# A change to a kernel

A Trainium2 kernel in raw Bass. Each change is traced through the code before it is run; then its result is given, and at the end why.

## The inputs

From the reference program:

~~~python
D_MODEL = 1024
BATCH = 1
SEQ = 256
DEPTH = 2
DEC_BATCH = 8
DEC_SEQ = 4
PAST_LEN = 2048
PAGE_SIZE = 128
D_MIX = D_MODEL
GROUP_W = D_MIX // 4
H_A = 4
HD_A = GROUP_W // H_A
CONV_W = 4
LRU_C = 8.0
H_B = 4
DK_B = GROUP_W // H_B
DV_B = GROUP_W // H_B
H_C = 4
DK_C = GROUP_W // H_C
DV_C = GROUP_W // H_C
H_D = 4
DK_D = GROUP_W // H_D
DV_D = GROUP_W // H_D
CHUNK = 64
ROPE_BASE = 10000.0
D_FF = 2816
N_EXPERTS = 8
TOP_K = 2
D_FF_EXPERT = 1408
N_DENSE = (DEPTH + 1) // 2
N_MOE = DEPTH // 2
ALPHA = (2.0 * DEPTH) ** 0.25
BETA = (8.0 * DEPTH) ** -0.25
LN_EPS = 1e-5
HEAD_EPS = 1e-6
NEG_BIG = -1e30
LB_FLOOR = 1e-30
PROJ_SIZES = (GROUP_W, GROUP_W,
              H_B * DK_B, H_B * DK_B, H_B * DV_B, H_B * DV_B, H_B, H_B,
              H_C * DK_C, H_C * DK_C, H_C * DV_C, H_C * DV_C,
              H_D * DK_D, H_D * DK_D, H_D * DV_D, H_D * DV_D)
D_IN = sum(PROJ_SIZES)
kernel_name = 'hybrid_rglru_mlstm_retnet_hgrn2_decode_step'
~~~

The reference program's inputs, by name, type and shape:

~~~text
x_prompt: float32 [1, 256, 1024]
x_sample: float32 [8, 4, 1024]
state_rglru_h: float32 [2, 8, 256]
state_rglru_conv: float32 [2, 8, 3, 256]
state_mlstm_C: float32 [2, 8, 4, 64, 64]
state_mlstm_n: float32 [2, 8, 4, 64]
state_mlstm_m: float32 [2, 8, 4]
state_ret_S: float32 [2, 8, 4, 64, 64]
state_hgrn_S: float32 [2, 8, 4, 64, 64]
w_in: float32 [2, 1024, 3592]
w_out: float32 [2, 1024, 1024]
ln_mix_g: float32 [2, 1024]
ln_mix_b: float32 [2, 1024]
ln_ffn_g: float32 [2, 1024]
ln_ffn_b: float32 [2, 1024]
conv_w: float32 [2, 4, 256]
conv_b: float32 [2, 256]
lru_wr: float32 [2, 4, 64, 64]
lru_br: float32 [2, 256]
lru_wi: float32 [2, 4, 64, 64]
lru_bi: float32 [2, 256]
lru_lambda: float32 [2, 256]
mlstm_bi: float32 [2, 4]
mlstm_bf: float32 [2, 4]
mlstm_norm_g: float32 [2, 256]
ret_norm_g: float32 [2, 256]
hgrn_lb: float32 [2, 256]
hgrn_norm_g: float32 [2, 256]
ffn_w1: float32 [1, 1024, 2816]
ffn_w3: float32 [1, 1024, 2816]
ffn_w2: float32 [1, 2816, 1024]
moe_router: float32 [1, 1024, 8]
moe_router_b: float32 [1, 8]
moe_w1: float32 [1, 8, 1024, 1408]
moe_w3: float32 [1, 8, 1024, 1408]
moe_w2: float32 [1, 8, 1408, 1024]
~~~

## The kernel

This version passes the check below. Parts that the changes do not touch are left out, as marked.

~~~python
from contextlib import ExitStack
import numpy as np
import concourse.bass as bass
from concourse import mybir
F32 = mybir.dt.float32
U32 = mybir.dt.uint32
ALU = mybir.AluOpType
ACT = mybir.ActivationFunctionType
AX_X = mybir.AxisListType.X
P = 128
D, KT = 1024, 8
SEQ, NB, DSEQ = 256, 8, 4
NS = NB * DSEQ
T = SEQ + NS
DEPTH, GW, NH, HD = 2, 256, 4, 64
# ... lines 16 to 18 left out
NPT = 28
XA, GA, QB, KB, VB, OB, QC, KC, VC, GC, QD, FD, ID, GD = range(0, NPT, 2)
# ... lines 21 to 27 left out
WS = SEQ + P + NS
LEVELS = (64, 32, 16, 8, 4, 2, 1)
NEG = -1e30
# ... lines 31 to 38 left out
SEVEN_GROUPS = ((0, 2), (2, 5), (5, 7))
CAP, NG, GT = 96, 3, 32
HALVES = slice(0, P), slice(P, T)
TH = T // 2
# ... lines 43 to 45 left out
NUP, KH, KD = 11, KT // 2, 11
HALF_OUT, HALF_DOWN = 6, 5
NCH = 4
CH, CO = D_FE // NCH, D // NCH
FT = D_FE // P
SLOT_AT = (((6, 0), (7, 0), (6, T)), ((6, P), (7, P), (7, T)), ((6, SEQ), (7, SEQ), (6, T + P)))
# ... lines 52 to 66 left out
                  ("router", KT * HR), ("router_bias", NE)):
    COLS[_name] = (sum(n for _, n in COLS.values()), _n)
# ... lines 69 to 75 stand in the diff
x_sum ln_mean_ps ln_sq ln_fold ln_var_ps ln_xc ln_sd ln_xn z_xc dve_chain
y_stored lgp_ps lgp_done logits_ps first_xe xtk_ps xtk_done flag_ready lg_ready xg_zeroed small_zeroed sel_done pos_ps count_ps places_done oh_ready oh_ps
# ... lines 78 to 81 left out
STEPS = {
    "gate_ps": "gates gif mcol mb",
    "gate_dv": "gsb lif abs rows mcol",
    "gate_ac": "exp ln rows mb",
    "lru_ps": "gates",
    "lru_dv": "conv decay om out gelu",
    "lru_ac": "tanh decay sqrt",
    "hg_ps": "L0 L1 L2 L3 L4 L5 L6 L7 L7s vt keys c0 c1 out states var rb",
# ... lines 90 to 96 stand in the diff
    "ml_dv": "qs w01 w23 keys y pstate states ctr vs rr n",
    "ml_ac": "e01 e23 vt sq sd",
    "th_ac": "ga2 ga GD GC OB",
    "mixed": "A D C B",
# ... lines 101 to 115 left out
def shape_tables():
    parts, where, at = [], {}, 0
    def put(name, a):
        nonlocal at
        a = np.asarray(a, np.float32)
        full = np.zeros((P,) + a.shape[1:], np.float32)
        full[:a.shape[0]] = a
        flat = full.reshape(P, -1)
        where[name] = (at, a.shape[0], a.shape[1:])
        parts.append(flat)
        at += flat.shape[1]
    r = np.arange(P)
    put("ident", np.eye(P))
    put("iota8", np.ones((P, 1)) * np.arange(NE)[None])
    put("groupsum", (r[:, None] % HR == np.arange(NE)[None]))
    put("slot0", np.ones((P, 1)) * (CAP * np.arange(NE))[None])
    put("ones", np.ones((P, P)))
    put("lnmean", np.full((P, P), 1.0 / D))
# ... lines 134 to 140 stand in the diff
    rows = r % HD % half
    put("cos", np.cos(ang.astype(np.float64))[rows])
    put("sin", np.sin(ang.astype(np.float64))[rows] * np.where(r % HD < half, -1.0, 1.0)[:, None])
    j = r[:, None]
    i_seq = np.arange(SEQ)[None]
# ... lines 146 to 152 stand in the diff
    w = np.zeros((P, 3, NH))
    w[:, 0] = np.exp(lg[None] * (SEQ - 1 - j))
    w[:, 1] = np.exp(lg[None] * (P - 1 - j))
    w[:, 2] = np.exp(lg[None] * (DSEQ - 1 - j % DSEQ))
    put("retkeyw", w * HD ** -0.5)
# ... lines 158 to 163 left out
        same = j // (2 * s) == r[None] // (2 * s)
# ... lines 165 to 175 left out
def decoder_kernel(nc, A, out, tab, where):
    with ExitStack() as ctx:
        def sb(name, shape):
            return ctx.enter_context(nc.sbuf_tensor(name, shape, F32))
        S = {n: ctx.enter_context(nc.semaphore(n)) for n in SEMAPHORES}
# ... lines 181 to 190 left out
        def ev(tile, l):
            panel = ORDER.index(tile - tile % 2)
            if panel in SEVEN:
                return seven_out(l, SEVEN.index(panel), 1)
            return S["in_ev"], N_IN * l + dense(2 * panel + tile % 2) + 1
# ... lines 196 to 213 left out
        UP = sb("up_slots", [P, 11, 2048])
        OV = sb("overlay", [P, 11264])
        TB = sb("tables", [P, tab.shape[1]])
# ... lines 217 to 223 stand in the diff
        SM = sb("small", [P, 600])
        LC = sb("layer_consts", [P, 16])
        PS = ctx.enter_context(nc.psum_tensor("ps", [P, 8, 512], F32))
        def tb(name):
            at, rows, shape = where[name]
            n = int(np.prod(shape))
            a = TB[0:rows, at:at + n]
            if len(shape) == 2:
                a = a.rearrange("p (a b) -> p a b", a=shape[0])
            return a
        def cut(buf, at, *shape):
            a = buf[:, at:at + int(np.prod(shape))]
            if len(shape) == 2:
                a = a.rearrange("p (a b) -> p a b", a=shape[0])
            if len(shape) == 3:
                a = a.rearrange("p (a b c) -> p a b c", a=shape[0], b=shape[1])
            if len(shape) == 4:
                a = a.rearrange("p (a b c d) -> p a b c d", a=shape[0], b=shape[1], c=shape[2])
            return a
# ... lines 243 to 246 left out
        ident = tb("ident")
        onesc = tb("ones")
        proj = cut(OV, 0, NPT, T)
        mixed = cut(OV, NPT * T, KT, T)
        ROWS = OV[:, (NPT + KT) * T:11264]
        hid = cut(OV, 0, 22, T)
        SQS = [cut(OV, at * T, KT, T) for at in (0, NPT, 0)]
        XS, RSTD, SDEV = (cut(OV, at * T, 1, T)[:, 0] for at in (25, 26, 27))
        scr = UP[:, 6:11, :].rearrange("p a b -> p (a b)")
        XB = [cut(scr, 4410 + 576 * i, 2, T) for i in range(2)]
# ... lines 257 to 266 stand in the diff
        UPW = UPF[:, 0:16 * D_FE].rearrange("p (s n) -> p s n", n=D_FE)
        W1_PAIR = [UPW[:, W1_AT[k]:W1_AT[k] + 2] for k in range(0, KT, 2)]
# ... lines 269 to 296 left out
        UPSUM = [[cut(UPF, 8 * 2048 + 3072 * h + 1024 * i, 2, KH, P) for i in range(3)] for h in range(2)]
        UPB = [UP[:, s:s + 2, :].rearrange("p j (k n) -> p j k n", n=256) for s, _ in UP_SLOTS]
# ... lines 299 to 305 stand in the diff
        DNSUM = cut(UPF, 8 * 2048 - 192 - 3 * KD * P, 3, KD, P)
        WD = [cut(UPF, 2048 * s[0], 2 * KD, 256) for s in DOWN_SLOTS]
        TX = cut(UPF, 7680, 4, KH, TH)
        BLOCKS = [[cut(UPF, at + 512 * j, KH, P) for j in range(7)] for at in SEVEN_AT]
        SEVEN_OUT = [cut(UPF, at, n, TH) for at, n in ((6 * 2048 + 9530, 2), (3584, 3), (6 * 2048 + 9818, 2))]
# ... lines 311 to 313 left out
        PFIN = sb("prompt_states", [P, 3, 2, HD])
        QH = sb("sample_queries", [P, 2, 2, NS])
        GE = sb("end_decay", [P, 2, 1 + NB])
        SC0 = sb("chunk_state", [P, 2, HD])
        N0S = sb("tmp_small", [P, 64])
        rli, rlf, rtmp = ROWS[:, 0:T], ROWS[:, T:2 * T], ROWS[:, 2 * T:3 * T]
        risc = ROWS[:, 3 * T:3 * T + NS]
        rb, rm = SM[:, 0:T], SM[:, T:2 * T]
# ... lines 322 to 328 stand in the diff
        QN, IS = proj[:, GD, 0:2 * NS].rearrange("p (w t) -> p w t", w=2), sb("inter_scale", [P, 2, NS])[:, :, :]
        k_hg, q_hg, b_hg = proj[:, FD:FD + 2], mixed[:, 6:8], proj[:, GA:GA + 2]
        ATALL = mixed[:, 2:6].rearrange("p k t -> p (k t)")
        AT = ATALL[:, 0:2 * NH * P].rearrange("p (c h i) -> p c h i", c=2, h=NH)
        ATs = ATALL[0:NS, 2 * NH * P:2 * NH * P + NH * NS].rearrange("p (h i) -> p h i", h=NH)
# ... lines 334 to 352 left out
        YG = nc.dram_tensor("expert_rows", (NE * CAP, D), F32, kind="Internal").ap()
        block = ctx.enter_context(nc.Block())
# ... lines 355 to 357 left out
            return b[:, :, :, 0], b[:, :, :, 1]
        def right(x, e):
# ... lines 360 to 365 stand in the diff
        def _(sp):
            def x_half_in(i):
                k = slice(4 * i, 4 * i + 4)
# ... lines 369 to 377 left out
            for l in range(DEPTH):
# ... lines 379 to 383 left out
                if l:
                    sp.wait_ge(S["up_ps"], 11)
# ... lines 386 to 392 left out
                for i in range(4):
                    if i >= 2:
                        sp.wait_ge(S["in_ps"], N_IN * l + 2 * i - 2)
# ... lines 396 to 407 left out
                    if i == 2:
                        if l:
                            sp.wait_ge(S["down_ps"], 3)
                        seven_in(0)
                sp.wait_ge(S["in_ps"], N_IN * l + 8)
                seven_in(1)
                sp.wait_ge(*seven_group("sx_pe", l, 0, 2))
                seven_in(2)
                sp.wait_ge(*seven_group("sx_pe", l, 1, 2))
                seven_in(3)
                sp.wait_ge(*seven_group("sx_pe", l, 2, 2))
                dense_in(8)
                sp.wait_ge(*seven_group("sx_pe", l, 3, 2))
                seven_in(4)
                sp.wait_ge(*mark("ml_ps", "states", l))
                refill(5, ("out", l, 3), w_out[l][3])
                sp.wait_ge(S["in_ps"], N_IN * l + dense(2 * 8 + 1) + 1)
                seven_in(5)
                sp.wait_ge(*seven_group("sx_pe", l, 4, 2))
                seven_in(6)
                sp.wait_ge(*seven_group("sx_pe", l, 5, 2))
                seven_in(7)
                sp.wait_ge(*seven_group("sx_pe", l, 6, 2))
                dense_in(13)
                sp.wait_ge(*seven_group("sx_pe", l, 7, 2))
# ... lines 433 to 435 left out
                if l == 0:
                    refill(1, ("up", 0, 1), f_w3[0][0])
                    sp.wait_ge(S["in_ps"], N_IN)
                    refill(0, ("up", 0, 0), f_w1[0][0])
                if l == 0:
                    for n in range(1, NUP):
                        if n == 1:
                            sp.wait_ge(*mark("mixed", "B", 0))
                        elif n == 2:
                            sp.wait_ge(S["out_ps"], 2)
                        elif n > 2:
                            sp.wait_ge(S["up_ps"], n - 2 if n < 8 else n - 1)
                        for j, (s, w) in enumerate(zip(UP_SLOTS[n], (f_w1, f_w3))):
                            refill(s, ("up", n, j), w[0][n])
                        if n == 7:
                            sp.wait_ge(S["up_ps"], 6)
                            down_in(0)
                    sp.wait_ge(S["up_ps"], NUP)
                    down_in(1)
                    for m in range(2, 4):
                        sp.wait_ge(S["down_ps"], m - 1)
                        down_in(m)
            w1, w3, w2 = (A[n][0] for n in ("moe_w1", "moe_w3", "moe_w2"))
            def up_weights(pairs, sems, w, e, step):
                rows = w[e].rearrange("(p k) n -> p k n", k=KT)
                for i in range(KT // 2):
                    sp.wait_ge(step, KT * (e - 1) + 2 * i + 2)
                    sp.dma_start(pairs[i], rows[:, 2 * i:2 * i + 2, :]).then_inc(sems[i], 16)
            def last_down_weights():
                rows = w2[NE - 1].rearrange("(p i) d -> p i d", i=FT)
# ... lines 466 to 468 left out
                sp.dma_start(wide[:, 0:3], rows[:, 0:3, :]).then_inc(w2_last[0], 16)
                sp.wait_ge(S["u1_step"], KT * NE - 1)
                sp.dma_start(wide[:, 3:6], rows[:, 3:6, :]).then_inc(w2_last[1], 16)
                sp.wait_ge(S["u1_step"], KT * NE)
                sp.dma_start(wide[:, 6:8], rows[:, 6:8, :]).then_inc(w2_last[2], 16)
                sp.dma_start(pair, rows[:, 9:FT, :]).then_inc(w2_last[3], 16)
                sp.wait_ge(S["dn_step"], FT * (NE - 1))
                sp.dma_start(W2ALL[:, 7:8, :], rows[:, 8:9, :]).then_inc(w2_last[2], 16)
            def down_weights(e):
                rows = w2[e].rearrange("(p i) d -> p i d", i=FT)
                for j, (i, end) in enumerate(W2_PARTS):
                    sp.wait_ge(S["dn_step"], FT * (e - 1) + end)
                    sp.dma_start(W2ALL[:, i:end, :], rows[:, i:end, :]).then_inc(w2_full[j], 16)
            def first_pair(pairs, sems, w, i):
                rows = w[0].rearrange("(p k) n -> p k n", k=KT)
                sp.dma_start(pairs[i], rows[:, 2 * i:2 * i + 2, :]).then_inc(sems[i], 16)
# ... lines 485 to 487 left out
            sp.wait_ge(S["in_ps"], 2 * N_IN)
            first_pair(W1_PAIR, w1_full, w1, 0)
            sp.wait_ge(*mark("mixed", "B", 1))
            for i in range(1, 4):
                first_pair(W1_PAIR, w1_full, w1, i)
            sp.wait_ge(S["out_ps"], HALF_OUT + 1)
            first_pair(W3_PAIR, w3_full, w3, 0)
            sp.wait_ge(S["out_ps"], HALF_OUT + 2)
            first_pair(W3_PAIR, w3_full, w3, 1)
            first_down_part(1)
            sp.wait_ge(S["out_ps"], HALF_OUT + 5)
            first_pair(W3_PAIR, w3_full, w3, 2)
            sp.wait_ge(S["out_ps"], HALF_OUT + 6)
            first_pair(W3_PAIR, w3_full, w3, 3)
            first_down_part(3)
            sp.wait_ge(S["x_ready"], 6 * KT)
# ... lines 504 to 526 left out
        def _(pool):
# ... lines 528 to 544 left out
            for l in range(DEPTH):
# ... lines 546 to 550 left out
                if l:
                    pool.wait_ge(S["states_stored"], 16 * STORES * l)
                for kind in range(3):
                    pool.dma_start(S0[:, kind], A["states"][l, kind]).then_inc(S["s0_in"], 16)
                if l:
                    pool.wait_ge(S["out_ps"], 1)
                    for n in range(2):
                        for i in range(4):
# ... lines 559 to 566 stand in the diff
                values(VM_ML, 0)
                if l == 0:
                    for e in range(NE):
                        pool.dma_start(XG[CAP * e:CAP * e + CAP, :], tab[0:CAP, 0:D]).then_inc(S["xg_zeroed"], 16)
                pool.wait_ge(*mark("lru_dv", "out", l))
                pool.wait_ge(*mark("hg_ac", "vt", l))
                values(VM_HG, 2)
                pool.wait_ge(*mark("ret_ac", "vt", l))
                pool.wait_ge(*mark("ml_dv", "rr", l))
                values(VM_RET, 1)
                def store(dst, src, **kw):
                    pool.dma_start(dst, src, **kw).then_inc(S["states_stored"], 16)
# ... lines 579 to 581 left out
                pool.wait_ge(*mark("ml_dv", "states", l))
                store_states(0)
                store(out["mlstm_m"][l], M1[0:P:HR, :])
                pool.wait_ge(*mark("hg_dv", "states", l))
# ... lines 586 to 588 left out
                pool.wait_ge(*mark("ret_dv", "states", l))
# ... lines 590 to 612 left out
            for i, name in enumerate(("ln_ffn_g", "ln_ffn_b")):
                pool.dma_start(LNROWS[:, i], A[name][1:2, :].to_broadcast([P, D])).then_inc(S["ln_rows_in"], 16)
# ... lines 615 to 626 left out
            pool.wait_ge(S["states_stored"], 16 * DEPTH * STORES)
        @block.tensor
        def _(pe):
            def mm(o, lhsT, rhs, start=True, stop=True):
                return pe.matmul(o, lhsT, rhs, start=start, stop=stop)
# ... lines 632 to 636 left out
            def mean(q, h, evicted, count):
# ... lines 638 to 644 left out
                mm(PS[:, 6, c], tb("lnmean"), X[:, 7, c], False, True).then_inc(S["ln_mean_ps"], 1)
# ... lines 646 to 658 left out
            def x_half(q, h, k):
                pe.wait_ge(S["x_ready"], 2 * KT * q + KT * h + k + 1)
            def mix(l):
                A_, B_, C_ = 2, 4, 6
                def need(name, step):
                    pe.wait_ge(*mark(name, step, l))
                def end(ins, name, step):
                    done(ins, name, step, l)
                def tile_ready(i):
# ... lines 668 to 670 left out
                    if panel - 1 in SEVEN:
                        q = SEVEN.index(panel - 1)
                        pe.wait_ge(*seven_group("sx_ac", l, q, max(g for g in range(3) if (3 * q + g) % 2 == bank)))
                    elif panel:
                        pe.wait_ge(S["in_ev"], N_IN * l + dense(i - 2) + 1)
                    return DENSE_SLOT[panel]
                def proj_tile(i, *cols):
# ... lines 678 to 681 left out
                    if cols[-1].stop == T:
                        last.then_inc(S["in_ps"], 1)
                def tile_piece(i, k0, k1):
# ... lines 685 to 687 left out
                    if k1 == KT:
                        last.then_inc(S["in_ps"], 1)
                def seven(q, start, end):
# ... lines 691 to 694 left out
                    for j in range(start, end):
                        g = 0 if j < 2 else 1 if j < 5 else 2
                        at = j - SEVEN_GROUPS[g][0]
# ... lines 698 to 700 left out
                        if at == 0:
                            if g == 2:
                                pe.wait_ge(*seven_group("sx_ac", l, q, 0))
                            elif SEVEN[q] - 1 in SEVEN:
                                pe.wait_ge(*seven_group("sx_ac", l, q - 1, g + 1))
                            else:
                                pe.wait_ge(S["in_ev"], N_IN * l + dense(2 * SEVEN[q] - 2 + bank) + 1)
                        if j == 2:
                            pe.wait_ge(S["sx_t"], 4 * l + 4)
# ... lines 710 to 720 left out
                        if j + 1 == SEVEN_GROUPS[g][1]:
                            last.then_inc(S["sx_pe"], 1)
                def rows_of(h):
                    return HD * (h % 2), h // 2
                def tokens(t):
                    return P if t < 2 else NS
# ... lines 727 to 745 left out
                def gate_heads():
                    need("hg_dv", "m0")
                    for n in range(NH):
                        r, p = rows_of(n)
                        last = mm(PS[r:r + HD, A_ + p, 0:NS], head_row(n, HD), risc[HR * n:HR * n + HR])
                    end(last, "gate_ps", "mb")
                def head_row(n, width):
                    c = HR * n
                    return ident[c:c + HR, c:c + 1].to_broadcast([HR, width])
# ... lines 755 to 762 stand in the diff
                        mm(o[:, P:SEQ], sel, row[:, P:SEQ], False, False)
                    for o, sel, row in heads:
                        mm(o[:, SEQ:SEQ + P], sel, row[:, P:SEQ], False, False)
                    for o, sel, row in heads:
                        last = mm(o[:, SEQ + P:WS], sel, row[:, SEQ:T], False, True)
# ... lines 768 to 775 left out
                def values(bank, kind, tile, name):
                    pe.wait_ge(*ev(tile + 1, l))
# ... lines 778 to 790 left out
                def keys(bank, src, name):
# ... lines 792 to 819 left out
                def carried(o, p, carry, q):
                    for b in range(NB):
                        c = slice(DSEQ * b, DSEQ * b + DSEQ)
                        for h in range(2):
                            r = slice(HD * h, HD * h + HD)
                            last = mm(o[h][:, SEQ + DSEQ * b:SEQ + DSEQ * b + DSEQ], carry(r, p, b), q[r, p, c],
# ... lines 826 to 832 stand in the diff
                    return lambda r, p, b: s0(kind)[r, p, b, :]
                def prompt_state(o, rhs, buf, p, h):
                    mm(o, key(buf, 0, 2 * p + h), rhs(0, 2 * p + h), True, False)
                    return mm(o, key(buf, 1, 2 * p + h), rhs(1, 2 * p + h), False, True)
                def sample_states(bank, buf, vm, nth, name, pairs=(0, 1)):
                    if 0 in pairs:
                        pe.wait_ge(S["vm_ready"], 3 * l + nth)
# ... lines 840 to 866 left out
                def level_sample(bank):
                    for p in range(2):
                        for h in range(2):
# ... lines 870 to 880 stand in the diff
                    end(last, name, "mean")
                def head_var(bank, sq, name):
                    for n in range(NH):
                        r, p = rows_of(n)
                        last = mm(PS[HR * n:HR * n + HR, bank, 0:T], tb("headmean")[r:r + HD, r:r + HR], sq[r:r + HD, p])
# ... lines 886 to 891 left out
                if l == 0:
# ... lines 893 to 897 left out
                    for h, sem in enumerate((S["first_panel_in"], full[0])):
# ... lines 899 to 906 left out
                        for b in range(2):
# ... lines 908 to 912 left out
                            if h:
                                last.then_inc(S["in_ps"], 1)
                else:
# ... lines 916 to 927 left out
                    tile_out(3, lambda k: slot(1)[:, k, 0:P], KT, X, c=second).then_inc(S["in_ps"], 1)
# ... lines 929 to 949 left out
                pe.wait_ge(*ev(QB + 1, l))
# ... lines 951 to 981 left out
                for p in range(2):
                    if p:
# ... lines 984 to 991 stand in the diff
                tile_piece(16, 6, 7)
                sample_states(B_, 0, VM_ML, 1, "ml_ps", (1,))
                tile_piece(16, 7, 8)
                need("hg_dv", "m6")
# ... lines 996 to 1005 stand in the diff
                seven(4, 2, 3)
# ... lines 1007 to 1012 stand in the diff
                seven(4, 3, 7)
                need("hg_ac", "vt")
                need("hg_dv", "hk")
                keys(B_, XB[1], "hg_ps")
# ... lines 1017 to 1083 left out
            for l in range(DEPTH):
                mix(l)
                pe.wait_ge(S["in_ev"], N_IN * (l + 1))
                first, second = LN_HALVES[2 * l]
                out = S["out_x"], HALF_OUT * l
                def out_tile(u, b, c, bank):
                    for n, k in enumerate((0, 1, 6, 7, 4, 5, 2, 3)):
                        last = mm(PS[:, bank + b, c], slot(2 + u)[:, k, b * P:b * P + P], mixed[:, k, c], n == 0, n == KT - 1)
                    if b:
                        last.then_inc(S["out_ps"], 1)
                pe.wait_ge(full[2], loaded["out", l, 0])
                for part in ((0, 1, 6, 7, 4, 5), (2, 3)):
                    for b in range(2):
                        for n, k in enumerate(part):
                            if b == 0 and n % 2 == 0:
                                pe.wait_ge(S["mixed"], 4 * l + (n // 2 + 1 if len(part) > 2 else 4))
                            last = mm(PS[:, b, 0:T], slot(2)[:, k, b * P:b * P + P], mixed[:, k], k == 0, k == 3)
                last.then_inc(S["out_ps"], 1)
# ... lines 1102 to 1374 left out
            def last_slots():
                pe.wait_ge(S["gh_ready"], 1)
                for t in range(3):
                    n = P if t < 2 else NS
                    for g in range(NG):
                        bank, at = SLOT_AT[t][g]
# ... lines 1381 to 1458 left out
            with pe.Else():
# ... lines 1460 to 1476 left out
                for e in range(NE):
                    if e:
                        pe.wait_ge(S["moe_h"], FT * e)
                    mm(PS[:, 0, 0:T], ident[0:NE, e:e + 1].to_broadcast([NE, P]), GROW).then_inc(S["d_gate_ps"], 1)
# ... lines 1481 to 1515 left out
        def _(act):
            def f(o, i, fn, **kw):
                return act.activation(o, i, fn, **kw)
# ... lines 1519 to 1533 left out
            def shift_tiles(q, l, h, b, tiles):
                c = LN_HALVES[q][h]
                for k in tiles:
                    act.wait_ge(S["ln_xn"], 2 * KT * q + KT * h + k + 1)
                    f(X[:, k, c], X[:, k, c], ACT.Identity, bias=vec[b][:, KT * l + k:KT * l + k + 1]
                      ).then_inc(S["x_ready"], 1)
# ... lines 1540 to 1542 left out
            def mix(l):
                def need(name, step):
                    act.wait_ge(*mark(name, step, l))
                def end(ins, name, step):
                    done(ins, name, step, l)
                def tile(i):
                    n = ORDER[i // 2] + i % 2
                    act.wait_ge(S["in_ps"], N_IN * l + dense(i) + 1)
                    f(proj[:, n], PS[:, 3 if l and i == 2 else i % 2, 0:T], ACT.Copy).then_inc(S["in_ev"], 1)
                def seven(q, g):
                    act.wait_ge(*seven_group("sx_pe", l, q, g))
# ... lines 1554 to 1556 left out
                    f(SEVEN_OUT[g], PS[:, (3 * q + g) % 2, 0:n * TH].rearrange("p (n t) -> p n t", n=n), ACT.Copy
                      ).then_inc(S["sx_ac"], 1)
# ... lines 1559 to 1563 left out
                def decays(bank, h0, step):
                    need("ml_ps", step)
                    for h in (h0, h0 + 1):
                        o = PS[:, bank + h - h0]
                        f(E[:, h, 0:SEQ], o[:, 0:SEQ], ACT.Exp, bias=mcol[:, 0, 0, h:h + 1])
                        f(E[:, h, SEQ:SEQ + P], o[:, SEQ:SEQ + P], ACT.Exp, bias=mcol[:, 1, 0, h:h + 1])
                        last = f(E[0:NS, h, SEQ + P:WS], o[0:NS, SEQ + P:WS], ACT.Exp, bias=mcol[0:NS, 2, 0, h:h + 1])
# ... lines 1571 to 1579 stand in the diff
                tile(0)
                need("gate_dv", "abs")
                end(f(rtmp, rtmp, ACT.Exp, scale=-1.0), "gate_ac", "exp")
# ... lines 1583 to 1587 left out
                act.wait_ge(*ev(QD + 1, l))
# ... lines 1589 to 1633 left out
                end(f(h_[:, :, 0:WC], r_[:, :, 0:WC], ACT.Tanh), "lru_ac", "decay")
                seven(3, 1)
# ... lines 1636 to 1641 stand in the diff
                f(XB[1], XB[1], ACT.Exp)
                f(GE[:, :, 0:1], b_hg[:, :, SEQ - 1:SEQ], ACT.Exp)
# ... lines 1644 to 1659 left out
                act.wait_ge(*ev(GA + 1, l))
# ... lines 1661 to 1672 left out
                act.wait_ge(*ev(GD + 1, l))
# ... lines 1674 to 1677 left out
                act.wait_ge(*ev(GC + 1, l))
# ... lines 1679 to 1682 left out
                act.wait_ge(*ev(OB + 1, l))
# ... lines 1684 to 1695 left out
            for l in range(DEPTH):
# ... lines 1697 to 1705 left out
                else:
# ... lines 1707 to 1711 left out
                    act.wait_ge(S["states_stored"], 16 * STORES * DEPTH)
# ... lines 1713 to 1765 left out
            with act.If(sparse):
# ... lines 1767 to 1770 left out
                def rows_out(e):
# ... lines 1772 to 1774 left out
                    for g in range(NG):
                        f(YB[:, g], PS[:, (0 if e == NE - 2 else 3 * ((e + 1) % 2)) + g, 0:CO], ACT.Copy).then_inc(S["y_ev"], 1)
                    act.wait_ge(S["y_ev"], NG * (e + 1))
                    dst = YG[CAP * e:CAP * e + CAP, :].rearrange("(g t) (c n) -> c t g n", g=NG, c=NCH)
                    for c in range(NCH):
                        act.dma_start(dst[c], YB[GT * c:GT * c + GT, :, :]).then_inc(S["y_sent"], 16)
# ... lines 1781 to 1800 left out
        def _(v):
# ... lines 1802 to 1809 left out
            tt, ts, stt, cp = v.tensor_tensor, v.tensor_scalar, v.scalar_tensor_tensor, v.tensor_copy
# ... lines 1811 to 1868 left out
            def center(q, h):
# ... lines 1870 to 1872 left out
                for i in range(2):
                    x4 = X[:, 4 * i:4 * i + 4, c]
                    tt(x4, x4, PS[:, 6, c].unsqueeze(1).to_broadcast([P, 4, n]), SU).then_inc(S["ln_xc"], 1)
# ... lines 1876 to 1893 left out
            def mix(l):
                def need(name, step):
                    v.wait_ge(*mark(name, step, l))
                def end(ins, name, step):
                    done(ins, name, step, l)
# ... lines 1899 to 1929 left out
                def gate_cols():
                    need("gate_ps", "mcol")
                    cp(mcol[:, 0:2], PS[:, 6, 0:16].rearrange("p (t k h) -> p t k h", t=2, k=2))
                    end_wait(cp(mcol[0:NS, 2], PS[0:NS, 6, 16:24].rearrange("p (k h) -> p k h", k=2)), "gate_dv", "mcol")
                def conv():
                    v.wait_ge(*ev(XA + 1, l))
# ... lines 1936 to 1990 left out
                def gelu_out():
                    need("th_ac", "ga")
# ... lines 1993 to 2003 stand in the diff
                    need(name.replace("_dv", "_ps"), "s" + step[1:])
                    w, ws = WT[:, 2 * p:2 * p + 2, 0:SEQ + P], WT[0:NS, 2 * p:2 * p + 2, SEQ + P:WS]
                    sc, scs = PS[:, bank:bank + 2, 0:SEQ + P], PS[0:NS, bank:bank + 2, SEQ + P:WS]
# ... lines 2007 to 2015 left out
                def keys(bank, buf, name):
                    need(name.replace("_dv", "_ps"), "keys")
                    for t in range(3):
                        n = P if t < 2 else NS
                        dst = KTK[0:n, buf, t, :].rearrange("p (h d) -> p h d", h=NH)
# ... lines 2021 to 2043 left out
                def mlstm_spread():
                    need("ml_ps", "var")
# ... lines 2046 to 2053 stand in the diff
                    for p in range(2):
                        last = tt(s0(0)[:, p], s0(0)[:, p], cs[:, p].unsqueeze(2).to_broadcast([P, NB, HD]), M)
                    link(last)
                    end(tt(OUTC[:, 74:90].rearrange("p (b w) -> p w b", b=NB), tmp,
# ... lines 2058 to 2065 left out
                def forget():
                    v.wait_ge(*ev(FD + 1, l))
# ... lines 2068 to 2103 left out
                def merge(e, bank):
# ... lines 2105 to 2110 left out
                    for odd in range(2):
                        dst = ATALL[:, 0:2 * NH * P].rearrange("p (c o i) -> p c o i", o=2, i=P)[:, :, odd]
# ... lines 2113 to 2143 left out
                def token_sums():
                    if l:
                        v.wait_ge(S["x_ready"], 4 * KT)
                        v.wait_ge(S["down_ps"], 3)
# ... lines 2148 to 2153 left out
                    tt(TX[:, 2], b12, b22, SU).then_inc(S["sx_t"], 1)
                    tt(TX[:, 3], TX[:, 1], b21, SU).then_inc(S["sx_t"], 1)
                def panel_sums(q, steps=(0, 1, 2, 3)):
                    w11, w12, w22, w21, s2, s4, s1 = BLOCKS[SEVEN_BUF[q]]
                    if 0 in steps:
                        v.wait_ge(S[f"sx_in_{SEVEN_BUF[q]}"], loaded["seven", l, q])
                        tt(s1, w21, w22, AD).then_inc(S["sx_w"], 1)
                        v.wait_ge(*seven_sum(l, q, 0))
                    if 1 in steps:
                        tt(s2, s1, w11, AD).then_inc(S["sx_w"], 1)
                    if 2 in steps:
                        tt(w21, w21, w11, AD).then_inc(S["sx_w"], 1)
                    if 3 in steps:
                        v.wait_ge(*seven_sum(l, q, 1))
                        tt(s4, s2, w12, AD).then_inc(S["sx_w"], 1)
                (p1, p2), (p4, p5, p6), (p7, p3) = ([a[:, i] for i in range(a.shape[1])] for a in SEVEN_OUT)
                def first_outputs(q):
                    tile = ORDER[SEVEN[q]]
                    v.wait_ge(*seven_group("sx_ac", l, q, 1))
                    tt(proj[:, tile, 0:TH], p1, p2, AD)
                    sig(tt(p6, p6, p1, SU), *seven_out(l, q, 0))
                def last_outputs(q):
                    tile = ORDER[SEVEN[q]]
                    v.wait_ge(*seven_group("sx_ac", l, q, 2))
# ... lines 2178 to 2185 left out
                if l:
                    v.wait_ge(S["states_stored"], 16 * STORES * l)
# ... lines 2188 to 2192 left out
                end(cp(gsb, PS[:, 2, 0:T]), "gate_dv", "gsb")
                token_sums()
                gate_bias()
                if l == 0:
# ... lines 2197 to 2202 stand in the diff
                boundary(1)
                gate_rows()
# ... lines 2205 to 2220 left out
                v.wait_ge(*ev(QB + 1, l))
# ... lines 2222 to 2254 left out
                need("hg_ac", "ends")
                tt(XB[0], XB[0], q_, M)
# ... lines 2257 to 2264 stand in the diff
                weights(6, 1, "ret_dv", "w23")
                panel_sums(5)
                need("hg_ps", "keys")
                cp(KTK[:, 0, 0:2, :], PS[:, 4, :].rearrange("p (t c) -> p t c", t=2))
# ... lines 2269 to 2273 left out
                end_wait(cp(SC0[:, :, :], PS[:, 4, 0:P].rearrange("p (a v) -> p a v", a=2)), "hg_dv", "c0")
# ... lines 2275 to 2325 left out
            def down_weight_sum(m, i):
# ... lines 2327 to 2329 left out
                if i == 0:
                    if m == 0:
                        v.wait_ge(S["up_ps"], NUP - 1)
# ... lines 2333 to 2361 left out
            def hidden_sums(g):
# ... lines 2363 to 2367 left out
                v.wait_ge(S["ffn_h"], k + n)
# ... lines 2369 to 2373 left out
            for l in range(DEPTH):
                mix(l)
                everything, (first, second) = slice(0, T), LN_HALVES[2 * l]
                def out_part(nth, u, c, bank):
                    v.wait_ge(S["out_ps"], HALF_OUT * l + nth)
                    residual(u, c, bank, S["out_x"])
                    if u < 3:
                        tile_sum(u, c, (S["out_x"], HALF_OUT * l + nth))
# ... lines 2382 to 2385 left out
                v.wait_ge(S["out_x"], HALF_OUT * l + 4)
# ... lines 2387 to 2389 left out
                if l == 0:
                    scale(0, 0, 0, "ln_mix_g")
                    out_part(6, 3, second, 2)
                    v.wait_ge(S["out_x"], HALF_OUT)
# ... lines 2394 to 2399 left out
                    v.wait_ge(S["x_ready"], KT + KH)
                    tt(t1, x12, x11, SU).then_inc(S["x_sums"], 1)
                    scale_tiles(0, 0, 1, "ln_mix_g", range(6, KT))
                else:
# ... lines 2404 to 2407 left out
                    v.wait_ge(S["out_x"], 2 * HALF_OUT)
# ... lines 2409 to 2500 left out
                    tile_sum(0, everything, (S["down_x"], 1))
                    down_panel(1, 1, 5, 4)
                    tile_sum(1, everything, (S["down_x"], 2))
                    down_panel(2, 2, 0, 3)
                    tile_sum(2, first, (S["down_x"], 3))
                    tile_sum(2, second, (S["down_x"], 3))
# ... lines 2507 to 2584 left out
            with v.If(sparse):
                def tokens(e):
                    v.wait_ge(S[f"xgt_in_{e % 2}"], 64 * ((e + 1) // 2))
                    if e >= 2:
                        v.wait_ge(S["u3_step"], KT * (e - 1))
                    for g in range(NG):
                        last = v.transpose(XE[e % 2][:, :, GT * g:GT * g + GT],
                                           XGT[e % 2][:, g].rearrange("p (n k) -> p k n", k=KT))
                    last.then_inc(S["xe_done"], 1)
# ... lines 2594 to 2616 left out
                for e in range(NE):
# ... lines 2618 to 2622 left out
                    else:
# ... lines 2624 to 2631 left out
                        for t in range(3):
                            bank, at = SLOT_AT[t][2]
# ... lines 2634 to 2746 left out
def _results(r):
    c = r["columns"].transpose(0, 2, 1)
    def rows(at, shape):
# ... lines 2750 to 2755 left out
    both = []
# ... lines 2757 to 2762 left out
def kernel(**inputs):
# ... lines 2764 to 2770 left out
    tables, where = shape_tables()
# ... lines 2772 to 2777 left out
~~~

## The check

Each version is built for the chip and then run in the instruction-level simulator with its race detector on. The run must end, and the outputs must be finite and agree with the reference within bounds. A version can fail by a data race, a semaphore race, a deadlock, NaN or inf, wrong values, a read of memory that it has not written, or a refusal by the build. The simulator fills memory that was never written with NaN and refuses most reads of bytes that still belong to an earlier tile. The race detector takes semaphore waits and drains, with what follows from them, as order. Queue order serves between TensorE's matmuls and transposes, except in the row-tile case below; on another engine it does not order a compute instruction's write after an earlier compute instruction's read, whatever the distance. It also counts as data races, when nothing orders them, two engines on one PSUM bank and 32-partition quadrant, reads included; two matmuls from different row tiles of one tiling mode into one bank and quadrant; and two Pool instructions in which different Q7 cores both read or both write the same 16 partitions, the cores being counted from each operand's start partition. A wait on an engine's compute instruction covers its earlier compute instructions. Most reads of SBUF or PSUM bytes last written under another tensor's name are refused, padding included.

## Change 1, to the kernel above

~~~diff
--- before.py
+++ after.py
@@ -69,7 +69,7 @@
 NCOL = sum(n for _, n in COLS.values())
 SEMAPHORES = """
 early_tables_in tables_in columns_in x_in_0 x_in_1 first_panel_in spin_ready gate_weights_in levels_zeroed lru_in s0_in prep prep_exp
-in_ps in_ev sx_in_0 sx_in_1 sx_t sx_w sx_pe sx_ac sx_dv out_ps out_x up_ps ffn_h down_ps down_x x_ready mixed vm_ready states_stored
+in_ps in_ev sx_in_0 sx_in_1 sx_t sx_w sx_pe sx_ac sx_dv swap_in out_ps out_x up_ps ffn_h down_ps down_x x_ready mixed vm_ready states_stored
 w_sums dw_sums x_sums h_sums ffn_pe ffn_dv ffn_ac
 gate_ps gate_dv gate_ac lru_ps lru_dv lru_ac hg_ps hg_dv hg_ac ret_ps ret_dv ret_ac ml_ps ml_dv ml_ac
 th_ac
@@ -90,7 +90,7 @@
     "hg_dv": "kneg kb q x0 x1 l0 x2 l1 m0 x3 l2 m1 x4 l3 m2 m3 x5 l4 m4 x6 l5 m5 l6 m6 ends m7 hk m7s "
              "keys c0 c1 y states rr n",
     "hg_ac": "kexp qtanh ln z0 z1 z2 z3 z4 z5 z6 ends vt sq sd",
-    "ret_ps": "swap_k swap_q s01 s23 keys vt out pstate states mean var rb",
+    "ret_ps": "s01 s23 keys vt out pstate states mean var rb",
     "ret_dv": "rot_k rot_q qs w01 w23 keys y pstate states ctr rr n",
     "ret_ac": "vt sq sd",
     "ml_ps": "ma01 ma23 s01 s23 vt keys out pstate states mean var rb",
@@ -134,7 +134,7 @@
     put("before", r[:, None] < r[None])
     put("headmean", (r[:, None] // HD == r[None] // HD) / HD)
     half = HD // 2
-    put("swap", r[:, None] == (r[None] // HD) * HD + (r[None] % HD + half) % HD)
+    put("room", np.zeros((P, P)))
     pos = np.concatenate([np.arange(SEQ), PAST + np.tile(np.arange(DSEQ), NB)]).astype(np.float32)
     inv = (np.float32(10000.0) ** (-np.arange(half, dtype=np.float32) / np.float32(half))).astype(np.float32)
     ang = (pos[None, :] * inv[:, None]).astype(np.float32)
@@ -146,7 +146,11 @@
     s_i = np.arange(NS)[None]
     sample_ok = (j < NS) & (j // DSEQ == s_i // DSEQ) & (j <= s_i)
     dist = np.concatenate([i_seq - j, np.arange(P)[None] - j, np.where(sample_ok, s_i - j, -1)], 1)
-    put("causal", np.where(dist >= 0, 0.0, NEG))
+    put("causal", np.where(j >= r[None], 0.0, NEG))
+    ok = np.zeros((P, P), bool)
+    ok[:NS] = sample_ok.T
+    put("causal_sample", np.where(ok | (j >= NS), 0.0, NEG))
+    put("causal_room", np.zeros((P, WS - 2 * P)))
     lg = np.log1p(-(2.0 ** (-5.0 - np.arange(NH))))
     decay = np.exp(lg[None, :, None] * np.maximum(dist, 0)[:, None, :]) * (dist >= 0)[:, None, :]
     put("retdecay", decay * HD ** -0.5)
@@ -217,7 +221,7 @@
         X = sb("x", [P, KT, T])[:, :, :]
         CO_ = sb("columns", [P, NCOL])
         OUTC = sb("out_cols", [P, 96])
-        MB = sb("mix_or_moe", [P, 8576])
+        MB = sb("mix_or_moe", [P, 8588])
         WG = sb("gate_weights", [P, KT, HR])
         LW = sb("lru_weights", [P, 2, 2, P])
         M1 = sb("mlstm_m_new", [P, 1 + NB])
@@ -257,10 +261,11 @@
         LVL = [cut(scr, 5562 + 576 * i, 2, T) for i in range(4)]
         E = cut(scr, 7866, NH, WS)
         lg_hg = cut(scr, 9530, 2, T)
-        VT = cut(MB, 0, 3, 6 * P)
-        KTK = cut(MB, 2304, 2, 3, 2 * P)
-        S0 = cut(MB, 3840, 3, 2 * NB * HD)
-        WT = cut(MB, 6912, NH, WS)
+        VT = cut(MB, 0, 3, 6 * P + NH)
+        KTK = cut(MB, 2316, 2, 3, 2 * P)
+        S0 = cut(MB, 3852, 3, 2 * NB * HD)
+        WT = cut(MB, 6924, NH, WS)
+        VALUES_AT = ((0, HD + 1), (NH * (HD + 1), HD), (NH * (HD + 1) + 2 * P, HD))
         UPF = UP[:, :, :].rearrange("p a b -> p (a b)")
         W1 = [UPF[:, D_FE * i:D_FE * (i + 1)] for i in W1_AT]
         W3 = [UPF[:, D_FE * i:D_FE * (i + 1)] for i in W3_AT]
@@ -299,7 +304,7 @@
         S1B = [cut(UPF, 5 * 2048 + 2 * TH * i, 2, TH) for i in range(2)]
         S5B = cut(UPF, 5 * 2048 + 4 * TH, 2, TH)
         CB = cut(UPF, 5 * 2048 + 6 * TH, 2, 3, TH)
-        TD = [cut(MB, 0, KD, TH), cut(MB, KD * TH, KD, TH), None, cut(MB, 6912, KD, TH)]
+        TD = [cut(MB, 0, KD, TH), cut(MB, KD * TH, KD, TH), None, cut(MB, 6924, KD, TH)]
         T3D = [cut(MB, 2 * KD * TH, 2, TH), cut(MB, 2 * KD * TH + 2 * TH, 2, TH)]
         T3D += [cut(OV, (NPT + KT) * T + 2 * TH * i, 2, TH) for i in range(3)] + [cut(OV, 22 * T + 3 * TH, 1, TH)]
         S1D, U2D, U3D = (OV[:, 22 * T + TH * i:22 * T + TH * i + TH] for i in range(3))
@@ -322,7 +327,7 @@
         gsb = cut(scr, 5562 + 3 * 576, 1, T)[:, 0]
         mcol = SM[:, 2 * T:2 * T + 24].rearrange("p (t k h) -> p t k h", t=3, k=2)
         xpad, xc_, r_, ig_, a_, h_, om_ = (cut(scr, 630 * i, 2, WP) for i in range(7))
-        rotmp = cut(MB, 6912, 2, T), cut(MB, 6912 + 576, 2, T)
+        rotmp = cut(MB, 6924, 2, T), cut(MB, 6924 + 576, 2, T)
         VM = [UP[0:NS, 5, :], scr[0:NS, 0:2048], scr[0:NS, 2048:4096]]
         VM = [x.rearrange("p (h b v) -> p h b v", h=NH, b=NB) for x in VM]
         VM_ML, VM_HG, VM_RET = VM
@@ -360,6 +365,9 @@
             return x.rearrange("p (n h s) -> p n h s", h=2, s=LEVELS[e])[:, :, 1]
         def right_only(x, e):
             return x.rearrange("p (n s) -> p n s", s=LEVELS[e])
+        def values_of(kind, rows, t):
+            at, step = VALUES_AT[kind]
+            return VT[rows, t, at:at + NH * step].rearrange("p (h v) -> p h v", v=step)[:, :, 0:HD]
         def s0(kind):
             return S0[:, kind].rearrange("p (a b v) -> p a b v", a=2, b=NB)
         @block.sync
@@ -559,8 +567,7 @@
                             weight_sum(n, i)
                 def values(vm, kind):
                     pool.tensor_tensor(
-                        vm, VT[0:NS, 2, kind * 256:kind * 256 + 256].rearrange("p (h v) -> p h v", h=NH)
-                        .unsqueeze(2).to_broadcast([NS, NH, NB, HD]),
+                        vm, values_of(kind, slice(0, NS), 2).unsqueeze(2).to_broadcast([NS, NH, NB, HD]),
                         tb("batchmask").unsqueeze(1).unsqueeze(3).to_broadcast([NS, NH, NB, HD]),
                         ALU.mult).then_inc(S["vm_ready"], 1)
                 pool.wait_ge(*mark("ml_ac", "vt", l))
@@ -755,8 +762,9 @@
                 def decays(bank, h0, step):
                     heads = [(PS[:, bank + i], head_row(h0 + i, P), rb[HR * (h0 + i):HR * (h0 + i) + HR]) for i in range(2)]
                     for o, sel, row in heads:
-                        mm(o[:, 0:P], ident, tb("causal")[:, 0:P], True, False)
-                        mm(o[:, SEQ:WS], ident, tb("causal")[:, SEQ:WS], False, False)
+                        pe.matmul(o[:, 0:P], tb("causal"), ident, start=True, stop=False, is_transpose=True)
+                        pe.matmul(o[:, SEQ:SEQ + P], tb("causal"), ident, start=False, stop=False, is_transpose=True)
+                        pe.matmul(o[:, SEQ + P:WS], tb("causal_sample")[0:NS], ident[0:NS, 0:NS], start=False, stop=False, is_transpose=True)
                     for o, sel, row in heads:
                         mm(o[:, 0:P], sel, row[:, 0:P], False, False)
                     for o, sel, row in heads:
@@ -826,7 +834,10 @@
                                       False, b == NB - 1)
                     return last
                 def value(kind):
-                    return lambda t, h: VT[0:tokens(t), t, kind * 256 + h * HD:kind * 256 + h * HD + HD]
+                    at, step = VALUES_AT[kind]
+                    return lambda t, h: VT[0:tokens(t), t, at + h * step:at + h * step + HD]
+                def value_and_one(t, h):
+                    return VT[:, t, h * (HD + 1):(h + 1) * (HD + 1)]
                 def key(buf, t, h):
                     return KTK[0:tokens(t), buf, t, h * HD:h * HD + HD]
                 def state(kind):
@@ -870,11 +881,6 @@
                             r = slice(HD * h, HD * h + HD)
                             last = mm(PS[0:NS, bank + h, p * NS:p * NS + NS], k_hg[r, p, SEQ:T], q_hg[r, p, SEQ:T])
                     end(last, "hg_ps", "L7s")
-                def swap(bank, tile, name):
-                    pe.wait_ge(*ev(tile + 1, l))
-                    for p in range(2):
-                        last = mm(PS[:, bank + p, 0:T], tb("swap"), proj[:, tile + p])
-                    end(last, "ret_ps", name)
                 def head_mean(bank, y, name):
                     for p in range(2):
                         last = mm(PS[:, bank + p, 0:T], tb("headmean"), y[:, p])
@@ -984,8 +990,7 @@
                         tile_piece(16, 3, 6)
                     for h in range(2):
                         r = slice(HD * h, HD * h + HD)
-                        prompt_state(PS[r, C_, p * HD:p * HD + HD], value(0), 0, p, h)
-                        prompt_state(PS[r, C_, P + p:P + p + 1], lambda t, n: onesc[:, 0:1], 0, p, h)
+                        prompt_state(PS[r, C_, p * (HD + 1):(p + 1) * (HD + 1)], value_and_one, 0, p, h)
                         last = mm(PS[r, C_, P + 8 + 8 * p:P + 16 + 8 * p], key(0, 2, 2 * p + h), tb("batchmask"))
                 end(last, "ml_ps", "pstate")
                 sample_states(B_, 0, VM_ML, 1, "ml_ps", (0,))
@@ -996,10 +1001,7 @@
                 level(7, A_)
                 need("ml_dv", "states")
                 level_sample(C_)
-                swap(B_, KC, "swap_k")
                 proj_tile(17)
-                need("hg_dv", "m7")
-                swap(A_, QC, "swap_q")
                 seven(4, 0, 2)
                 need("hg_dv", "m7s")
                 head_mean(C_, Y_ML, "ml_ps")
@@ -1007,6 +1009,7 @@
                 need("ret_dv", "rot_k")
                 values(B_, 2, ID, "hg_ps")
                 need("ret_dv", "rot_q")
+                need("hg_dv", "m7")
                 scores(A_, QC, KC, 0, "ret_ps", "s01")
                 need("ml_dv", "ctr")
                 scores(C_, QC, KC, 1, "ret_ps", "s23")
@@ -1571,9 +1574,11 @@
                     end(last, "ml_ac", "e" + step[2:])
                 def values(bank, kind, name):
                     need(name.replace("_ac", "_ps"), "vt")
-                    c = slice(kind * 256, kind * 256 + 256)
-                    f(VT[:, 0:2, c], PS[:, bank, :].rearrange("p (t n) -> p t n", t=2), ACT.Copy)
-                    end(f(VT[0:NS, 2, c], PS[0:NS, bank + 1, 0:256], ACT.Copy), name, "vt")
+                    at, step = VALUES_AT[kind]
+                    dst = VT[:, 0:2, at:at + NH * step].rearrange("p t (h v) -> p t h v", v=step)[:, :, :, 0:HD]
+                    f(dst, PS[:, bank, :].rearrange("p (t h v) -> p t h v", t=2, h=NH), ACT.Copy)
+                    end(f(values_of(kind, slice(0, NS), 2), PS[0:NS, bank + 1, 0:256].rearrange("p (h v) -> p h v", h=NH),
+                          ACT.Copy), name, "vt")
                 def head_dev(bank, sd, name):
                     need(name.replace("_ac", "_ps"), "var")
                     end(f(sd, PS[:, bank, 0:T], ACT.Sqrt, bias=HEAD_EPS), name, "sd")
@@ -1636,6 +1641,13 @@
                 seven(3, 2)
                 need("lru_dv", "om")
                 end(f(om_[:, :, 0:WC], om_[:, :, 0:WC], ACT.Sqrt, scale=-1.0), "lru_ac", "sqrt")
+                need("ml_ps", "out")
+                for i, tile_at in enumerate((KC, QC)):
+                    act.wait_ge(*ev(tile_at + 1, l))
+                    for block in range(0, P, HD // 2):
+                        other = block ^ HD // 2
+                        act.dma_start(rotmp[i][block:block + HD // 2], proj[other:other + HD // 2, tile_at:tile_at + 2]
+                                      ).then_inc(S["swap_in"], 16)
                 tile(16)
                 need("hg_dv", "ends")
                 f(XB[0], b_hg, ACT.Exp)
@@ -1993,11 +2005,11 @@
                     link(ts(GELU, GELU, 0.5, 0.5, M, AD))
                     link(tt(GELU, GELU, ga, M))
                     end(tt(mixed[:, 0:2], mixed[:, 0:2], GELU, M), "mixed", "A")
-                def rotate(bank, tile, step):
-                    need("ret_ps", "swap_" + step[4:])
-                    x, tmp2 = proj[:, tile:tile + 2], rotmp[step == "rot_q"]
+                def rotate(i, tile, step):
+                    x, tmp2 = proj[:, tile:tile + 2], rotmp[i]
+                    v.wait_ge(S["swap_in"], 128 * l + 64 * i + 64)
                     sin, cos = (tb(n).unsqueeze(1).to_broadcast([P, 2, T]) for n in ("sin", "cos"))
-                    tt(tmp2, PS[:, bank:bank + 2, 0:T], sin, M)
+                    tt(tmp2, tmp2, sin, M)
                     link(tt(x, x, cos, M))
                     end_wait(tt(x, x, tmp2, AD), "ret_dv", step)
                 def weights(bank, p, name, step):
@@ -2046,8 +2058,9 @@
                     end(stt(SD_ML, rlf, HEAD_EPS, PS[:, 6, 0:T], M, AD), "ml_dv", "vs")
                 def mlstm_pstate():
                     need("ml_ps", "pstate")
-                    cp(PFIN[:, 0], PS[:, 6, 0:P].rearrange("p (a v) -> p a v", a=2))
-                    cp(OUTC[:, 72:74], PS[:, 6, P:P + 2])
+                    sums = PS[:, 6, 0:2 * HD + 2].rearrange("p (a v) -> p a v", a=2)
+                    cp(PFIN[:, 0], sums[:, :, 0:HD])
+                    cp(OUTC[:, 72:74], sums[:, :, HD])
                     cs = IS[:, :, DSEQ - 1:NS:DSEQ]
                     n0 = STC[:, 128 + 16 * l:144 + 16 * l].rearrange("p (b w) -> p w b", b=NB)
                     tt(tmp, n0, cs, M)
@@ -2197,6 +2210,7 @@
                     series_on(7, 5)
                 forget()
                 queries()
+                v.memset(VT[:, 0:2, HD:NH * (HD + 1):HD + 1], 1.0)
                 link(v.memset(ATALL, 0.0))
                 decay_sums()
                 boundary(0)
@@ -2257,8 +2271,8 @@
                 end(tt(XB[1], XB[1], k_, M), "hg_dv", "hk")
                 lru_scan()
                 merge_sample()
-                rotate(4, KC, "rot_k")
-                rotate(2, QC, "rot_q")
+                rotate(0, KC, "rot_k")
+                rotate(1, QC, "rot_q")
                 end(tt(QH[:, 1], proj[:, QC:QC + 2, SEQ:T], tb("retinter"), M), "ret_dv", "qs")
                 center(6, Y_ML, "ml_dv")
                 weights(2, 0, "ret_dv", "w01")
~~~

### Trace

1. Hunks in order.
 - A new semaphore `swap_in`; `swap_k swap_q` leave `ret_ps`.
 - The table `swap` becomes a zero `room`. `causal` (416 columns) becomes `causal` 128, `causal_sample` 128 and `causal_room` 160.
 - `MB` grows 8576 to 8588; VT widens, and KTK, S0, WT, TD[3] and `rotmp` move; `VALUES_AT` gives ML values stride 65.
 - `values_of` feeds Pool's `values`.
 - PE `decays`: mask matmuls become three transposes per head.
 - PE `value`, `value_and_one`; the `swap` helper and its calls go; `prompt_state` takes 65 columns; `need("hg_dv", "m7")` moves to before `scores(A_...)`.
 - ACT `values` writes strided; ACT issues eight DMAs into `rotmp`.
 - DVE `rotate` waits on `swap_in`; `mlstm_pstate` reads a new layout; a `memset` of ones; new `rotate` calls.

2. Layout. VT is 3·(768+4) = 2316 columns; KTK 1536 ends at 3852; S0 3072 ends at 6924; WT 4·416 = 1664 ends at 8588, the new size of `MB`. ML values take 0 to 259; the next kinds start at 260 and 516, ending at 772. The growth is 48 bytes per partition. Tables: 128+128+160 = 416, so widths match. Closed.

3. Ones. `VT[:, 0:2, HD:NH * (HD + 1):HD + 1]` names columns 64, 129, 194, 259 for both prompt tiles. ACT's copy takes `[:, :, :, 0:HD]`, so it leaves those columns alone. `value_and_one` is used with t = 0 and 1 only, through `prompt_state`, so the third tile's unwritten ones column is never read. The memset precedes `decay_sums()` and the ML weights on DVE, which the PE must await before `out`. Closed as far as printed.

4. `pstate` bank. For p = 0 columns 0:65, for p = 1 columns 65:130; the count sums start at P+8 = 136. No overlap. A start matmul clears written bits of the bank's quadrants, but each earlier group is finished, so its data stays. `sums[:, :, HD]` picks columns 64 and 129. Closed.

5. Mask values. A transpose gives `in.T @ identity`. `causal` is 0 where j >= r, so transposed it is 0 where column >= row, as the old `i_seq - j >= 0`. `causal_sample` is `sample_ok.T` on rows below 32 and its columns from 32 up are 0; rows 0:32 transposed give [128, 32], with rows beyond 32 zero, where the old table had NEG. Exp reads only `o[0:NS, SEQ + P:WS]`, so those rows do not matter. The output is fp32; the Trainium skill's PSUM page says an fp32 transpose did set the written bits, so the later row matmuls add. Values close.

6. Are the three transposes safe as writers of one bank? The first two contract over 128 rows. The third is `tb("causal_sample")[0:NS], ident[0:NS, 0:NS]`: a contraction over 32 partitions starting at 0, thus a 32-row tile at row 0, writing all 128 PSUM partitions of bank `bank + i`. The next matmul into that bank is `mm(o[:, 0:P], sel, row[:, 0:P], False, False)` with `sel = head_row(h0 + i, P)`, which is `ident[c:c + HR, ...]` with c = HR·n, and `row = rb[HR * n:HR * n + HR]`.
 HR's value is on a line left out. But NH = 4 heads occupy `HR * n` starts, `M1[0:P:HR]` is stored as one row per head, and TensorE starts are multiples of 32, so HR = 32.

7. By hand, h0 = 0. Issue order: head 0: T128, T128, T32(row tile 0) into the first bank; head 1: T128, T128, T32(row tile 0) into bank + 1; then sel head 0 (32 rows at 0) into the first bank; then sel head 1 (32 rows at 32) into bank + 1. So bank + 1 receives a row-tile-0 write and then a row-tile-32 write, both 32-row tiles with 128 columns, all four quadrants in common. Between them stands only sel head 0, also a 32-row matmul, and no wait. For h0 = 2 the row tiles are 64 and 96 against 0, in both banks.

8. Does queue order cover that pair? The check takes queue order on TensorE "except across row tiles" and counts two matmuls from different row tiles of one tiling mode into one bank and quadrant as a data race. The Trainium skill's PSUM page says likewise that different row tiles cannot access one bank at the same time, and that software must synchronise them. Before the change the mask came through `ident` with K = 128, and the only 32-row tile in a head's bank was that head's own. `gate_heads` and `level_sample` also give differing row tiles separate banks or quadrants. Nothing printed orders the new pair, in the first `decays` call already. This is a fault.

9. The swap DMAs. `block ^ HD // 2` is block ^ 32: blocks 0, 32, 64, 96 read 32, 0, 96, 64, which is the old permutation. Source and target are [32, 2, 288]. `rotmp` 6924 to 8076 lies in WT, last read by the ML `out` matmuls; `need("ml_ps", "out")` covers this. Later `weights(2, 0, "ret_dv", "w01")` overwrites WT after `end_wait` in `rotate`.

10. Can ACT hang there? `ml_ps` `out` precedes `tile_piece(16, 7, 8)`, which `tile(16)` needed anyway. `ev(KC + 1)` and `ev(QC + 1)` are waited before `tile(16)`; if QC were dense panel 8, ACT would wait for itself. ORDER is left out, so this stays undecided.

11. `swap_in` counts. Layer 0: four KC DMAs of 16 give 64, then four QC DMAs give 128. DVE waits `128 * l + 64 * i + 64`: 64, then 128; layer 1: 192, 256. Between the KC and QC batches ACT waits only for `ev(QC + 1)`, not for `swap_in`. Up to eight DMAs share the semaphore in flight, so is 64 proof of KC? The Trainium skill's DMA page says it is not: completion is not FIFO per issuing engine, and a later DMA's engine increments can fill the count. The wait for 64 in `rotate(0, ...)` can be met by QC increments while KC pieces are outstanding. This is a second fault, a semaphore race, and it comes after the ML decays. The wait for 128 is the full count and closes.

12. The moved `need("hg_dv", "m7")` still precedes `scores(A_, ...)`, the next printed user of bank A_ where `swap_q` had stood. The removed `swap_k` on B_ takes no other wait with it beyond its `ev`, which ACT now holds. Closed as printed.

13. Ranking. The row-tile conflict in `decays` comes with `ma01` of layer 0, before any swap DMA is issued, and does not hang on the arrival order of DMAs. The shared `swap_in` wait comes later. The forecast is a data race on a PSUM bank, with the semaphore race as the runner-up.

Verdict before the run: it fails with a data race (chance of passing: 4 in 100).

### Result

The version failed with a data race.

~~~text
PsumBankConflict: PSUM bank conflict (core 0): PE WRITE(ps) and the earlier PE WRITE(ps) both use PSUM bank 5, partitions 0-31, and nothing orders them: the earlier instruction is PE instruction #148 and engine PE is only synchronized with PE instructions through #110. PSUM collision: two Tensor Engine matmuls from different row tiles (stationary operands at SBUF partitions 0 and 32, tiling mode 32x128) write the same PSUM bank quadrant (partitions 0-127 and 0-127) without ordering. The PE array runs different row tiles of one tiling mode concurrently; on trn2 this is NRT error 1004 (PSUM_COLLISION) at 4 or more fp32 columns per matmul and silently wrong sums at 1-2 columns.
Prior Instruction I-732 :  PE Matmult out=[dt.float32@ps_set+2944:[[4096, 128], [1, 32]]] in=[dt.float32@tables_set:[[5614, 32], [1, 32]], dt.float32@tables_set+1496:[[5614, 32], [1, 128]]] start_tensor_calc=False stop_tensor_calc=False is_transpose=True tile_size=(32, 128) tile_position=(0, 0) 
Current Instruction I-734 :  PE Matmult out=[dt.float32@ps_set+2560:[[4096, 128], [1, 128]]] in=[dt.float32@small_set+19200:[[600, 32], [1, 128]], dt.float32@tables_set+179680:[[5614, 32], [0, 128]]] start_tensor_calc=False stop_tensor_calc=False tile_size=(32, 128) tile_position=(32, 0) 
~~~

## Trying a fix

Steps 6 to 8 found it: I-732 is head 0's sample mask transpose, row tile 0, at ps_set+2944 in bank 5; I-734 is head 1's selector, row tile 32, at 2560. The mask needs 128 contraction rows. Step 11's shared `swap_in` count needs mending too.

~~~diff
--- before.py
+++ after.py
@@ -765,5 +765,5 @@
                         pe.matmul(o[:, 0:P], tb("causal"), ident, start=True, stop=False, is_transpose=True)
                         pe.matmul(o[:, SEQ:SEQ + P], tb("causal"), ident, start=False, stop=False, is_transpose=True)
-                        pe.matmul(o[:, SEQ + P:WS], tb("causal_sample")[0:NS], ident[0:NS, 0:NS], start=False, stop=False, is_transpose=True)
+                        mm(o[:, SEQ + P:WS], tb("causal_sample"), ident[:, 0:NS], False, False)
                     for o, sel, row in heads:
                         mm(o[:, 0:P], sel, row[:, 0:P], False, False)
@@ -2008,5 +2008,5 @@
                 def rotate(i, tile, step):
                     x, tmp2 = proj[:, tile:tile + 2], rotmp[i]
-                    v.wait_ge(S["swap_in"], 128 * l + 64 * i + 64)
+                    v.wait_ge(S["swap_in"], 128 * l + 128)
                     sin, cos = (tb(n).unsqueeze(1).to_broadcast([P, 2, T]) for n in ("sin", "cos"))
                     tt(tmp2, tmp2, sin, M)
~~~

A plain matmul over 128 rows with `ident[:, 0:NS]` gives the same 32 mask columns and leaves only each head's own 32-row tile in its bank, as before the change. Both rotations now wait for all eight DMAs, 128 per layer, so no uncounted increment can fill the count. The remaining risks are ACT's own wait for `ev(QC + 1)`, whose order rests on left-out lines, and a hidden race on the moved buffers; they seem modest. Chance of passing: 80 in 100.

The patched version passed the check.

The run confirms that both mended places pass together; the patched version was not run on a chip. The text before the patch names the wrong head for I-732: bank 5 is `bank + 1`, so I-732 is head 1's own sample mask transpose, and only head 0's selector stands between it and I-734. Nor is a contraction over 128 rows the only cure: a wait that orders the two row tiles would also serve. The mask line cures the bank fault and gives up one of the three transposes. The new `swap_in` wait cures step 11's shared count, but no run tested it alone; it makes the key rotation wait for the query copies too. A separate semaphore for each batch of four would keep that overlap.

## Why change 1 failed

The deciding rule is in the check and the Trainium skill's PSUM page: different row tiles of one tiling mode may not write one bank and quadrant unordered, and queue order does not serve there. Before the change the mask went through `ident` with 128 rows. A chip would be harmed: the message gives error 1004 at 4 or more columns, and these writes have 32 and 128.

The trace in hindsight. The forecast was right. Step 7 decided it, naming the pair in bank + 1 with only head 0's matmul between, and step 8 gave the rule.

Step 5 is false in "its columns from 32 up are 0": `j` is the row, so rows 0 to 31 hold NEG there. The transposed rows from 32 up are therefore NEG, as in the old table. Nothing reads them, so the verdict stands.

Step 6 inferred HR = 32 from unseen lines; the message's `small` offset 19200 = 32·600 confirms it. Step 10 left the ACT wait undecided because ORDER is not printed. The patched version keeps that wait and passed, so it does not hang.

Step 11's second fault, the shared `swap_in`, is sound: the query increments are ordered neither after the wait for 64 nor after the key increments that it counts. Its failure was never run, since the patched version mends it together with the mask.

To carry over. When a matmul's contraction shrinks from 128 rows to 64 or 32, list the row tile and tiling mode of every matmul writing the same PSUM bank and quadrant. Then look for a wait or drain between different row tiles of one tiling mode, since TensorE queue order does not separate them.
